# A change to a kernel

A Trainium2 kernel in Tile. Each change is traced through the code before it is run; then its result is given, and at the end why.

## The inputs

From the reference program:

~~~python
D_MODEL = 2048
BATCH = 1
SEQ = 512
DEPTH = 1
D_MIX = D_MODEL
GLA_HEADS = 4
GLA_DK = 64
GLA_DV = 128
GLA_GATE_RANK = 16
GLA_GATE_NORMALIZER = 16.0
HGRN_HEADS = 4
HGRN_DK = 128
HGRN_DV = 128
MLA_HEADS = 8
MLA_Q_RANK = 512
MLA_KV_RANK = 512
MLA_NOPE = 128
MLA_ROPE = 64
MLA_DV = 128
ROPE_THETA = 10000.0
D_FF = -(-8 * D_MODEL // (3 * 256)) * 256
CHUNK = 64
Q_BLOCK = 128
EPS = 1e-6
IN_SIZES = (
    GLA_HEADS * GLA_DK,
    GLA_HEADS * GLA_DK,
    GLA_HEADS * GLA_DV,
    GLA_GATE_RANK,
    GLA_HEADS * GLA_DV,
    HGRN_HEADS * HGRN_DK,
    HGRN_HEADS * HGRN_DK,
    HGRN_HEADS * HGRN_DV,
    HGRN_HEADS * HGRN_DV,
    MLA_Q_RANK,
    MLA_KV_RANK,
    MLA_ROPE,
)
D_IN = sum(IN_SIZES)
kernel_name = "hybrid_gla_hgrn2_mla_sandwich_trunk"
_first_inputs = setup_inputs
_narrow_inputs = setup_inputs
~~~

The reference program's inputs, by name, type and shape:

~~~text
x: float32 [1, 512, 2048]
positions: int32 [1, 512]
attn_pre_norm: float32 [1, 2048]
w_in: float32 [1, 2048, 4688]
gla_gate_w2: float32 [1, 16, 256]
gla_gate_b: float32 [1, 256]
gla_out_norm: float32 [1, 128]
hgrn_lb_logits: float32 [1, 512]
hgrn_out_norm: float32 [1, 128]
mla_q_norm: float32 [1, 512]
mla_wq_b: float32 [1, 512, 1536]
mla_kv_norm: float32 [1, 512]
mla_wkv_b: float32 [1, 512, 2048]
mla_out_norm: float32 [1, 1024]
w_out: float32 [1, 2048, 2048]
attn_post_norm: float32 [1, 2048]
ffn_pre_norm: float32 [1, 2048]
w_gate: float32 [1, 2048, 5632]
w_up: float32 [1, 2048, 5632]
w_down: float32 [1, 5632, 2048]
ffn_post_norm: float32 [1, 2048]
~~~

## The kernel

This version passes the check below. Parts that the changes do not touch are left out, as marked.

~~~python
from contextlib import ExitStack
import numpy as np
import concourse.bass as bass
import concourse.tile as tile
from concourse import mybir
F32 = mybir.dt.float32
F32R = mybir.dt.float32r
I32 = mybir.dt.int32
U8 = mybir.dt.uint8
AF = mybir.ActivationFunctionType
ALU = mybir.AluOpType
PSUM = bass.MemoryType.PSUM
P = 128
S = 512
D = 2048
KT = D // P
DFF = 5632
FT = DFF // P
EPS = 1e-6
NTT = S // P
NU = 62
NMIX = 15
NEXT = 22
NR = 3
NHU = 30
NEA = 8
NPRE = 26
NUNIT = FT
NLAST = 6
NWARM = 0
LEVELS = (64, 32, 16, 8, 4, 2, 1)
O_GQ, O_GK, O_GV, O_GLOW, O_GOUT = 0, 256, 512, 1024, 1040
O_HQ, O_HF, O_HI, O_HOUT = 1552, 2064, 2576, 3088
O_QC, O_KVC, O_KPE = 3600, 4112, 4624
C_PRE, C_POST, C_FFN = 0, 16, 32
C_MQ, C_MKV, C_MO = 48, 52, 56
C_GO, C_HO, C_LB, C_GB = 64, 65, 66, 70
C_INVF, C_SGN = 72, 73
NCC = 74
TWO_PI = 2.0 * np.pi
M23 = float(1.5 * 2 ** 23)
M34 = float(1.5 * 2 ** 34)
def _bits12(v):
    m, e = np.frexp(v)
    return float(np.ldexp(np.floor(m * 4096.0), e - 12))
CW1 = _bits12(TWO_PI)
CW2 = _bits12(TWO_PI - CW1)
CW3 = float(np.float32(TWO_PI - CW1 - CW2))
class Net:
    def __init__(self, tc, t, out):
        self.tc = tc
        self.nc = tc.nc
        self.t = t
        self.out = out
        self.uid = 0
    def nm(self, s):
        self.uid += 1
        return f"{s}{self.uid}"
    def u(self, dt=F32):
        return self.U.tile([P, 512], dt, tag="u", name=self.nm("u"))
    def mx(self, dt=F32):
        return self.M.tile([P, 512], dt, tag="m", name=self.nm("m"))
    def sm(self, n=4, dt=F32):
        return self.C.tile([P, 8], dt, tag="small", name=self.nm("sm"), bufs=20)[:, :n]
    def acc(self):
        return self.PA.tile([P, 512], F32, tag="acc", name=self.nm("acc"))
    def aux(self):
        return self.PX.tile([P, 512], F32, tag="aux", name=self.nm("aux"))
    def hp(self, off=40000):
        return self.tc.high_priority(off)
    def wload(self, src, n=1024):
        st = self.R.tile([P, 1024], F32, tag="ws", name=self.nm("ws"), bufs=NR)[:, :n]
        self.nc.sync.dma_start(st, src)
        return st
    def whi(self, st, n=1024):
        h = self.R.tile([P, 1024], F32R, tag="wh", name=self.nm("wh"), bufs=NR)[:, :n]
        self.nc.scalar.activation(h, st, AF.Copy)
        return h
    def wlo(self, st, h, n=1024, pool=0):
        nc = self.nc
        lo = self.R.tile([P, 1024], F32R, tag="wl", name=self.nm("wl"), bufs=NR)[:, :n]
        d = n - pool
        nc.vector.tensor_tensor(lo[:, :d], st[:, :d], h[:, :d], op=ALU.subtract)
        if pool:
            nc.gpsimd.tensor_tensor(lo[:, d:], st[:, d:], h[:, d:], op=ALU.subtract)
        return lo
    def wsplit(self, src, n=1024):
        with self.hp():
            st = self.wload(src, n)
            h = self.whi(st, n)
            return h, self.wlo(st, h, n)
    def mm3(self, ps, ah, al, bh, bl, start, stop):
        mm = self.nc.tensor.matmul
        mm(ps, lhsT=ah, rhs=bh, start=start, stop=False)
        mm(ps, lhsT=ah, rhs=bl, start=False, stop=False)
        mm(ps, lhsT=al, rhs=bh, start=False, stop=stop)
    def split(self, src, hi=None, lo=None, alloc=None):
        alloc = alloc or self.u
        hi = alloc(F32R) if hi is None else hi
        lo = alloc(F32R) if lo is None else lo
        self.nc.scalar.activation(hi, src, AF.Copy)
        self.nc.vector.tensor_tensor(lo, src, hi, op=ALU.subtract)
        return hi, lo
    def gemm_fm(self, w, blk, xs, evac, ps=None):
        nk = len(xs)
        ps = ps or [self.acc(), self.acc()]
        for kc in range(nk // 4):
            wh, wl = self.wsplit(w[blk, kc])
            for k4 in range(4):
                k = kc * 4 + k4
                xh, xl = xs[k]
                for c in range(2):
                    sl = slice(k4 * 256 + c * P, k4 * 256 + (c + 1) * P)
                    self.mm3(ps[c], wh[:, sl], wl[:, sl], xh, xl, k == 0, k == nk - 1)
        with self.hp():
            for c in range(2):
                evac(c, ps[c])
    def gemm_tm(self, w, blk, xs, evac):
        nk = len(xs)
        ps = [self.acc() for _ in range(NTT)]
        for kc in range(nk // 2):
            wh, wl = self.wsplit(w[blk, kc])
            for k2 in range(2):
                k = kc * 2 + k2
                xh, xl = xs[k]
                ws = slice(k2 * 512, (k2 + 1) * 512)
                for tt in range(NTT):
                    ts = slice(tt * P, (tt + 1) * P)
                    self.mm3(ps[tt], xh[:, ts], xl[:, ts], wh[:, ws], wl[:, ws],
                             k == 0, k == nk - 1)
        with self.hp():
            for tt in range(NTT):
                evac(tt, ps[tt])
    def rstd(self, ss, n, cols, eng=None):
        nc = self.nc
        eng = eng or nc.vector
        v = self.sm(cols)
        nc.vector.tensor_scalar(v, ss, 1.0 / n, EPS, op0=ALU.mult, op1=ALU.add)
        ii = self.sm(cols, I32)
        nc.vector.tensor_scalar(ii, v.bitcast(I32), 1, None, op0=ALU.logical_shift_right)
        y = self.sm(cols)
        nc.vector.tensor_scalar(y.bitcast(I32), ii, -1.0, 1597463007.0,
                                op0=ALU.mult, op1=ALU.add)
        w = self.sm(cols)
        eng.tensor_scalar(v, v, -0.5, None, op0=ALU.mult)
        for _ in range(3):
            eng.tensor_tensor(w, y, y, op=ALU.mult)
            eng.tensor_tensor(w, w, v, op=ALU.mult)
            if eng is nc.vector:
                eng.scalar_tensor_tensor(y, w, 1.5, y, op0=ALU.add, op1=ALU.mult)
            else:
                eng.tensor_scalar(w, w, 1.5, None, op0=ALU.add)
                eng.tensor_tensor(y, y, w, op=ALU.mult)
        return y
    def colsum(self, sqs, ps=None):
        ps = self.aux()[:, :NTT] if ps is None else ps
        for tt in range(NTT):
            for i, sq in enumerate(sqs):
                self.nc.tensor.matmul(ps[:, tt:tt + 1], lhsT=sq[:, tt * P:(tt + 1) * P],
                                      rhs=self.one, start=i == 0, stop=i == len(sqs) - 1)
        return ps
    def bcast(self, r):
        ps = self.aux()
        for tt in range(NTT):
            self.nc.tensor.matmul(ps[:, tt * P:(tt + 1) * P],
                                  lhsT=r[:, tt:tt + 1].broadcast_to([P, P]),
                                  rhs=self.ident, start=True, stop=True)
        return ps
    def colrms(self, sqs, n):
        return self.rstd(self.colsum(sqs), n, NTT)
    def run(self, ctx):
        tc, nc, t = self.tc, self.nc, self.t
        E = ctx.enter_context
        self.C = E(tc.tile_pool(name="cst", bufs=1))
        self.R = E(tc.tile_pool(name="ring", bufs=1))
        self.U = E(tc.tile_pool(name="uni", bufs=NU))
        self.PA = E(tc.tile_pool(name="pacc", bufs=4, space=PSUM))
        self.PX = E(tc.tile_pool(name="paux", bufs=4, space=PSUM))
        nc.scalar.preload_act_table_set("natural_log_exp_and_others")
        self.consts()
        with tc.tile_pool(name="mix", bufs=NMIX) as self.M:
            c = lambda shape, dt, name: self.M.tile(shape, dt, name=name, bufs=1)
            self.rmask = c([P, 512], F32, "rmask")
            self.causal = c([P, 640], F32, "causal")
            self.w2 = c([P, 256], F32, "w2")
            self.rbx = c([P, 512], F32, "rbx")
            self.kph = c([P, 512], F32R, "kph")
            self.kpl = c([P, 512], F32R, "kpl")
            self.mixer()
        with tc.tile_pool(name="ec", bufs=1, reuse_waits="tile") as self.EC:
            self.wout()
        with tc.tile_pool(name="ext", bufs=NEXT, reuse_waits="tile") as self.M:
            self.down()
    def consts(self):
        nc, t = self.nc, self.t
        c = lambda shape, dt, name: self.C.tile(shape, dt, name=name)
        self.col = c([P, NCC], F32, "col")
        with self.hp():
            nc.sync.dma_start(self.col, t["cols"])
        self.ident = c([P, P], F32, "ident")
        nc.scalar.dma_start(self.ident, t["ident"])
        self.one = c([P, 1], F32, "one")
        nc.gpsimd.memset(self.one, 1.0)
        self.lmask = c([P, 7 * 64], U8, "lmask")
    def g(self, i):
        return self.col[:, i:i + 1]
    def load_xk(self, k):
        nc, t = self.nc, self.t
        with self.hp():
            st = self.mx()
            nc.sync.dma_start(st, t["xT"][k])
            xh, xl = self.u(F32R), self.u(F32R)
            nc.scalar.activation(xh, st, AF.Copy, scale=self.g(C_PRE + k))
            nc.vector.scalar_tensor_tensor(xl, st, self.g(C_PRE + k), xh,
                                           op0=ALU.mult, op1=ALU.subtract)
            self.x.append((xh, xl))
        if k == 0:
            self.xss = st
            nc.scalar.activation(st, st, AF.Square)
        else:
            nc.scalar.activation(st, st, AF.Square)
            (nc.vector if k % 2 else nc.gpsimd).tensor_tensor(self.xss, self.xss, st, op=ALU.add)
    def wfirst(self, src):
        nc = self.nc
        r = [self.R.tile([P, 1024], dt, tag=tag, name=self.nm(tag), bufs=NR)
             for dt, tag in ((F32, "ws"), (F32R, "wh"), (F32R, "wl"))]
        for k in range(4):
            st, h, lo = (v[:, k * 256:(k + 1) * 256] for v in r)
            with self.hp():
                nc.sync.dma_start(st, src[:, k * 256:(k + 1) * 256])
                nc.scalar.activation(h, st, AF.Copy)
                nc.vector.tensor_tensor(lo, st, h, op=ALU.subtract)
            self.load_xk(k)
        return r[1], r[2]
    def first_blocks(self, w, evac):
        nc, t = self.nc, self.t
        self.x = []
        wz = self.mx(F32R)
        nc.vector.memset(wz.bitcast(F32), 0.0)
        wp = self.aux()
        for i in range(NWARM):
            nc.tensor.matmul(wp, lhsT=wz[:, :P], rhs=wz, start=True, stop=True)
        ps = [[self.acc(), self.acc()] for _ in range(2)]
        for kc in range(KT // 4):
            for b in range(2):
                if kc == 0 and b == 0:
                    wh, wl = self.wfirst(w[b, kc])
                else:
                    wh, wl = self.wsplit(w[b, kc])
                if b == 1 and kc < 3:
                    for k in range(kc * 4 + 4, kc * 4 + 8):
                        self.load_xk(k)
                for k4 in range(4):
                    k = kc * 4 + k4
                    xh, xl = self.x[k]
                    for c in range(2):
                        sl = slice(k4 * 256 + c * P, k4 * 256 + (c + 1) * P)
                        self.mm3(ps[b][c], wh[:, sl], wl[:, sl], xh, xl, k == 0, k == KT - 1)
        self.rx = self.C.tile([P, NTT], F32, name="rx")
        with self.hp():
            nc.vector.tensor_copy(self.rx, self.colrms([self.xss], D))
            nc.scalar.copy(self.rbx, self.bcast(self.rx))
        for b in range(2):
            for c in range(2):
                evac(c, ps[b][c])
        lm = self.mx(I32)[:, :7 * 64]
        nc.sync.dma_start(lm, t["lmask"])
        nc.vector.tensor_copy(self.lmask, lm)
        nc.sync.dma_start(self.rmask, t["rmask"])
        nc.sync.dma_start(self.causal, t["causal"])
        nc.sync.dma_start(self.w2[64:80, :], t["w2"])
    def mixer(self):
        nc, t = self.nc, self.t
        wf, wt = t["wf"], t["wt"]
        def scaled(dst, fn=None, mul=None):
            def ev(c, ps):
                o = self.u()
                dst.append(o)
                if mul is None:
                    nc.vector.tensor_tensor(o, ps, self.rbx, op=ALU.mult)
                else:
                    nc.vector.scalar_tensor_tensor(o, ps, mul, self.rbx,
                                                   op0=ALU.mult, op1=ALU.mult)
                if fn is not None:
                    nc.scalar.activation(o, o, fn)
            return ev
        def tokmaj(dst, fn=AF.Copy):
            def ev(tt, ps):
                o = self.u()
                dst.append(o)
                nc.scalar.activation(o, ps, fn, scale=self.rx[:, tt:tt + 1])
            return ev
        hf, hq, hi, gk, gq, gv, qc, kvc = ([] for _ in range(8))
        self.first_blocks(wf, scaled(hf))
        for b in range(2, 4):
            self.gemm_fm(wf, b, self.x, scaled(hq, AF.Silu))
        self.gemm_tm(wt, 0, self.x, tokmaj(hi))
        self.prep_lb()
        y = [None] * 16
        done = []
        def hgrn(h):
            k, b = self.hgrn_prep(h, hf[h])
            yield
            yield from self.gla_group(hq[h], k, b, 1.0, [(hi, h, 0, P, 4 + h)], done)
        def gla(p):
            b = self.gla_prep(p, kpe)
            yield
            yield from self.gla_group(gq[p], gk[p], b, 1.0 / 16.0,
                                      [(gv, 2 * p, 0, 64, 2 * p),
                                       (gv, 2 * p + 1, 64, 128, 2 * p + 1)], done)
        def weave(*gens):
            gens = list(gens)
            while gens:
                for g in list(gens):
                    if next(g, 0) == 0:
                        gens.remove(g)
        weave(hgrn(0), hgrn(1))
        weave(hgrn(2), hgrn(3))
        kpe = self.low80()
        self.gemm_fm(wf, 4, self.x, scaled(gk))
        self.gemm_fm(wf, 5, self.x, scaled(gq, None, 0.125))
        self.gemm_tm(wt, 1, self.x, tokmaj(gv))
        self.qz = [self.u() for _ in range(4)]
        self.nqz = 0
        for z in self.qz:
            nc.gpsimd.memset(z, 0.0)
        weave(gla(0), gla(1))
        del self.qz
        for b in range(6, 8):
            self.gemm_fm(wf, b, self.x, scaled(qc))
        for b in range(8, 10):
            self.gemm_fm(wf, b, self.x, scaled(kvc))
        self.rope_tables()
        self.rope_k(kpe)
        self.lat_norm(qc, C_MQ)
        self.lat_norm(kvc, C_MKV)
        gates = {}
        for b in (3, 2):
            gates[b] = []
            self.gemm_tm(wt, b, self.x, tokmaj(gates[b], AF.Silu))
        del self.x
        kvn = [self.split(x) for x in kvc]
        qn = [self.split(x) for x in qc]
        def finish():
            for idx, o, r in done:
                sg = gates[2 + idx // 4]
                hs = slice(idx % 4 * P, (idx % 4 + 1) * P)
                for c in range(NTT):
                    cs = slice(c * P, (c + 1) * P)
                    nc.vector.scalar_tensor_tensor(o[:, cs], o[:, cs], r[:, c:c + 1],
                                                   sg[c][:, hs], op0=ALU.mult, op1=ALU.mult)
                y[idx] = o
        self.finish = finish
        self.mla(qn, kvn, y)
        self.y = y
        self.wps2 = {b: [self.aux(), self.aux()] for b in range(2)}
        for kc in range(2, 4):
            for b in range(2):
                self.wout_chunk(y, b, kc, self.wps2[b])
    def prep_lb(self):
        nc = self.nc
        lg = self.col[:, C_LB:C_LB + 4]
        c = lambda n: self.C.tile([P, 4], F32, name=n)
        e, lb, self.lba, self.lbc, self.lbn = c("lbe"), c("lbv"), c("lba"), c("lbc"), c("lbn")
        nc.vector.tensor_tensor(e, lg, lg, op=ALU.subtract)
        nc.scalar.activation(e, e, AF.Exp)
        nc.vector.reciprocal(lb, e)
        nc.vector.tensor_tensor(e, e, lb, op=ALU.mult)
        nc.vector.tensor_tensor(lb, e, e, op=ALU.subtract)
        nc.vector.tensor_scalar(self.lba, lb, 1e-18, None, op0=ALU.max)
        nc.scalar.activation(self.lba, self.lba, AF.Ln)
        nc.vector.tensor_scalar(e, lb, 0.0, -1e30, op0=ALU.is_le, op1=ALU.mult)
        nc.vector.tensor_tensor(self.lba, self.lba, e, op=ALU.add)
        nc.scalar.activation(self.lbc, lb, AF.Ln, scale=-1.0, bias=1.0)
        nc.vector.tensor_scalar(self.lbn, self.lba, -1.0, None, op0=ALU.mult)
    def softlog(self, src, bias=0.0):
        nc = self.nc
        l = self.mx()
        nc.scalar.activation(l, src, AF.Abs, bias=bias)
        nc.scalar.activation(l, l, AF.Exp, scale=-1.0)
        nc.scalar.activation(l, l, AF.Ln, bias=1.0)
        return l
    def scan(self, lg):
        b = self.mx()
        self.nc.vector.tensor_tensor_scan(b, self.rmask, lg, 0.0, op0=ALU.mult, op1=ALU.add)
        return b
    def hgrn_prep(self, h, x):
        nc = self.nc
        l = self.softlog(x)
        nc.vector.scalar_tensor_tensor(x, x, 0.0, l, op0=ALU.min, op1=ALU.subtract)
        nc.vector.tensor_scalar(x, x, self.lbc[:, h:h + 1], None, op0=ALU.add)
        l2 = self.softlog(x, self.lbn[:, h:h + 1])
        nc.vector.scalar_tensor_tensor(l, x, self.lba[:, h:h + 1], l2, op0=ALU.max, op1=ALU.add)
        b = self.scan(l)
        nc.scalar.activation(x, l, AF.Exp)
        nc.vector.tensor_scalar(x, x, -1.0, 1.0, op0=ALU.mult, op1=ALU.add)
        return x, b
    def low80(self):
        nc, t = self.nc, self.t
        ps = self.acc()
        for kc in range(2):
            wh, wl = self.wsplit(t["w80"][kc], 640)
            for k8 in range(8):
                k = kc * 8 + k8
                sl = slice(k8 * 80, (k8 + 1) * 80)
                self.mm3(ps[:80, :], wh[:, sl], wl[:, sl], *self.x[k], k == 0, k == KT - 1)
        o = self.u()
        with self.hp():
            nc.vector.tensor_tensor(o[:80], ps[:80], self.rbx[:80], op=ALU.mult)
        return o
    def gla_prep(self, p, low):
        nc = self.nc
        ps = self.aux()
        nc.tensor.matmul(ps, lhsT=self.w2[64:80, p * P:(p + 1) * P], rhs=low[64:80, :],
                         start=True, stop=True)
        z = self.mx()
        nc.scalar.activation(z, ps, AF.Identity, bias=self.g(C_GB + p))
        l = self.softlog(z)
        nc.vector.scalar_tensor_tensor(z, z, 0.0, l, op0=ALU.min, op1=ALU.subtract)
        return self.scan(z)
    def gla_group(self, q, k, b, esc, heads, done):
        nc = self.nc
        mm = nc.tensor.matmul
        nh = len(heads)
        A = []
        for (_, _, p0, p1, _) in heads:
            ps = self.aux()
            for c in range(NTT):
                cs = slice(c * P, (c + 1) * P)
                mm(ps[:, cs], lhsT=k[p0:p1, cs], rhs=q[p0:p1, cs], start=True, stop=True)
            a = self.mx()
            nc.vector.tensor_tensor(
                a.rearrange("p (c i) -> p c i", c=NTT), ps.rearrange("p (c i) -> p c i", c=NTT),
                self.ident.rearrange("p (o i) -> p o i", o=1).broadcast_to([P, NTT, P]),
                op=ALU.mult)
            A.append(a)
        pair = nh == 2
        kts = [self.mx(), self.mx()]
        for li, s in enumerate(LEVELS):
            nb = S // (2 * s)
            v3 = lambda ap: ap.rearrange("p (n t s) -> p n t s", n=nb, t=2)
            bv = v3(b)
            ref = bv[:, :, 0, s - 1:s].broadcast_to([P, nb, s])
            d = self.mx()
            dv = v3(d)
            nc.vector.tensor_tensor(dv[:, :, 1, :], bv[:, :, 1, :], ref, op=ALU.subtract)
            if s > 1:
                nc.vector.tensor_tensor(dv[:, :, 0, :], ref, bv[:, :, 0, :], op=ALU.subtract)
                nc.scalar.activation(d, d, AF.Exp, scale=esc)
                kt = kts[li % 2]
            else:
                nc.scalar.activation(dv[:, :, 1, :], dv[:, :, 1, :], AF.Exp, scale=esc)
                kt = k
            if li < 2:
                nc.gpsimd.tensor_tensor(kt, k, d, op=ALU.mult)
            elif s > 1:
                nc.gpsimd.tensor_tensor(v3(kt)[:, :, 0, :], v3(k)[:, :, 0, :], dv[:, :, 0, :],
                                        op=ALU.mult)
            m = P - s
            if pair:
                qt = self.qz[self.nqz % len(self.qz)]
                self.nqz += 1
                for h in range(2):
                    hs = slice(64 * h, 64 * h + 64)
                    c3 = lambda ap: ap[hs].rearrange("p (c n) s -> p c n s", c=NTT)
                    nc.vector.tensor_tensor(
# ... lines 467 to 474 left out
            else:
                qt = self.M.tile([P, 256], F32, tag="qt", name=self.nm("qt"), bufs=4)
# ... lines 477 to 505 left out
        for c in range(3):
            nc.tensor.transpose(ps[:, c * P:(c + 1) * P], d[:, c * P:(c + 1) * P], self.ident)
        kt = self.mx()
        nc.scalar.copy(kt[:, :n3], ps[:, :n3])
# ... lines 510 to 543 left out
    def rope_tables(self):
# ... lines 545 to 547 left out
        V = nc.vector
# ... lines 549 to 565 left out
    def rope(self, x, p1, y):
        nc = self.nc
        xs = self.mx()
        for b in range(0, p1, 64):
            nc.scalar.copy(xs[b:b + 32], x[b + 32:b + 64])
            nc.scalar.copy(xs[b + 32:b + 64], x[b:b + 32])
        nc.gpsimd.tensor_tensor(xs[:p1], xs[:p1], self.sinT[:p1], op=ALU.mult)
        nc.vector.tensor_tensor(y[:p1], x[:p1], self.cosT[:p1], op=ALU.mult)
        nc.vector.tensor_tensor(y[:p1], y[:p1], xs[:p1], op=ALU.add)
    def rope_k(self, low):
        nc = self.nc
        y = self.mx()
        self.rope(low, 64, y)
        nc.scalar.copy(y[64:128], y[0:64])
        self.split(y, self.kph, self.kpl)
# ... lines 581 to 593 left out
    def mla(self, qn, kvn, y):
# ... lines 595 to 603 left out
                def ev_v(tt, ps):
                    o = self.u()
                    nc.scalar.copy(o, ps)
                    v.append(o)
# ... lines 608 to 661 left out
        def transp(s, nk):
            pt = self.aux()
            for c in range(0, nk, P):
                nc.tensor.transpose(pt[:, c:c + P], s[:, c:c + P], self.ident)
            pT = self.mx()
            nc.scalar.copy(pT[:, :nk], pt[:, :nk])
            return pT
# ... lines 669 to 695 left out
        NUN = 8 * NTT
# ... lines 697 to 710 left out
    def wout_chunk(self, y, b, kc, ps, ts=slice(0, S)):
        wh, wl = self.wsplit(self.t["wo"][b, kc])
        for k4 in range(4):
            k = kc * 4 + k4
            yh, yl = y[k]
            for c in range(2):
                sl = slice(k4 * 256 + c * P, k4 * 256 + (c + 1) * P)
                self.mm3(ps[c][:, ts], wh[:, sl], wl[:, sl], yh[:, ts], yl[:, ts],
                         k % 8 == 0, k % 8 == 7)
    def wout_pre(self, y):
        nc = self.nc
        for i in range(8):
            ps = self.aux()
            for c in range(NTT):
                cs = slice(c * P, (c + 1) * P)
                nc.tensor.transpose(ps[:, cs], y[i][:, cs], self.ident)
            gain = self.g(C_GO if i < 4 else C_HO)
            hi, lo = self.u(F32R), self.u(F32R)
# ... lines 729 to 736 left out
    def wout(self):
# ... lines 738 to 740 left out
        with ExitStack() as ea:
            self.M = ea.enter_context(tc.tile_pool(name="ea", bufs=NEA, reuse_waits="tile"))
# ... lines 743 to 753 left out
    def ev(self):
        return self.EC.tile([P, 256], F32, tag="ev", name=self.nm("ev"), bufs=5)
    def gv(self):
        return self.EC.tile([P, 512], F32, tag="g", name=self.nm("g"), bufs=4)
    def bridge(self, q01, ea):
        tc, nc, t, y = self.tc, self.nc, self.t, self.y
        H = (slice(0, 256), slice(256, 512))
        tt_ = nc.vector.tensor_tensor
        x2d, hd, pcd = t["x2d"], t["hd"], t["pcd"]
        ss = self.C.tile([P, 16], F32, name="ss2")
# ... lines 764 to 766 left out
        hq = lambda: self.M.tile([P, 256], F32, tag="hq", name=self.nm("hq"), bufs=12)
        rm = [self.EC.tile([P, 256], F32, name=f"rm{i}") for i in range(2)]
        r2 = [self.EC.tile([P, 256], F32, name=f"r2{i}") for i in range(2)]
        def at(d, i, f, *args):
            d.setdefault(i, []).append((f, args))
        def ocolsum():
            rs["o"] = self.colsum([self.ssum])
        def orstd():
            rs["o"] = self.rstd(rs["o"], 1024, NTT)
        def obcast():
            rs["o"] = self.bcast(rs["o"])
        def ocopy():
            self.rbm = self.u()
            nc.scalar.copy(self.rbm, rs["o"])
        def ofix(k):
            m, q = self.ms[k], q01[k // 2][k % 2]
            nc.gpsimd.tensor_tensor(q, q, self.rbm, op=ALU.mult)
            nc.gpsimd.tensor_tensor(m, m, q, op=ALU.add)
            sq = mss if k == 0 else q
            nc.scalar.activation(sq, m, AF.Square)
            if k:
                nc.gpsimd.tensor_tensor(mss, mss, sq, op=ALU.add)
        def wout_mm(b, kc, hf):
            def f(wh, wl):
                if kc % 2 == 0:
                    al = self.aux if kc else self.acc
                    ps[b, hf, kc // 2] = al()[:, :256], al()[:, :256]
                p = ps[b, hf, kc // 2]
                for k4 in range(4):
                    k = kc * 4 + k4
                    yh, yl = y[k]
                    for c in range(2):
                        sl = slice(k4 * 256 + c * P, k4 * 256 + (c + 1) * P)
                        self.mm3(p[c], wh[:, sl], wl[:, sl], yh[:, H[hf]], yl[:, H[hf]],
                                 k % 8 == 0, k % 8 == 7)
            return f
        def evac(b, hf):
            if hf == 0:
                self.ms += [self.u(), self.u()]
            m = [self.ms[2 * b + c][:, H[hf]] for c in range(2)]
            for c in range(2):
                tt_(m[c], ps[b, hf, 1][c], self.rbm[:, H[hf]], op=ALU.mult)
            for c in range(2):
                tt_(m[c], m[c], ps[b, hf, 0][c], op=ALU.add)
            sqs[b, hf] = []
            for c in range(2):
                sq = hq()
                nc.scalar.activation(sq, self.ms[2 * b + c][:, H[hf]], AF.Square)
                if b < 7:
                    nc.gpsimd.tensor_tensor(mss[:, H[hf]], mss[:, H[hf]], sq, op=ALU.add)
                sqs[b, hf].append(sq)
        def colsum(hf):
            p = self.aux()
            for i in range(2):
                tt = 2 * hf + i
                ws = [mss[:, tt * P:(tt + 1) * P]]
                ws += [q[:, i * P:(i + 1) * P] for q in sqs[7, hf]]
                for j, wq in enumerate(ws):
                    nc.tensor.matmul(p[:, i:i + 1], lhsT=wq, rhs=self.one,
                                     start=j == 0, stop=j == len(ws) - 1)
            rs[hf] = p[:, :2]
        def rstd(hf):
            rs[hf] = self.rstd(rs[hf], D, 2)
        def bcast(hf):
            p = self.aux()
            for i in range(2):
                nc.tensor.matmul(p[:, i * P:(i + 1) * P],
                                 lhsT=rs[hf][:, i:i + 1].broadcast_to([P, P]),
                                 rhs=self.ident, start=True, stop=True)
            rs[hf] = p[:, :256]
        def rcopy(dst, hf):
            nc.scalar.copy(dst[hf], rs[hf])
        xr = {}
        def xload(hf, k):
            xr[k] = hq()
            nc.sync.dma_start(xr[k], t["xT"][k][:, H[hf]])
        def xk(hf, k):
            m, x = self.ms[k][:, H[hf]], xr.pop(k)
            nc.vector.scalar_tensor_tensor(m, m, self.g(C_POST + k), rm[hf],
                                           op0=ALU.mult, op1=ALU.mult)
            nc.gpsimd.tensor_tensor(m, x, m, op=ALU.add)
        trp = {}
        def tr(kq, tt):
            p = trp[kq, tt] = self.aux()
            for k4 in range(4):
                nc.tensor.transpose(p[:, k4 * P:(k4 + 1) * P],
                                    self.ms[kq * 4 + k4][:, tt * P:(tt + 1) * P], self.ident)
        def trout(kq, tt):
            p = trp.pop((kq, tt))
            o, q = self.mx(), self.mx()
            nc.scalar.copy(o, p)
            nc.sync.dma_start(x2d[tt, kq], o)
            nc.scalar.activation(q, o, AF.Square, accum_out=ss[:, 4 * tt + kq:4 * tt + kq + 1])
        def rstd2(hf):
            r = self.sm(2)
            nc.vector.reduce_sum(r, ss[:, 8 * hf:8 * hf + 8].rearrange("p (t k) -> p t k", t=2),
                                 axis=mybir.AxisListType.X)
            rs[hf] = self.rstd(r, D, 2)
        A = {n: [None] * 8 for n in ("A11", "A12", "A22", "S1", "S2", "S3", "S4")}
        def asplit(n, k, x):
            a = A[n][k] = self.u(F32R)
            nc.scalar.activation(a[:, :256], x, AF.Copy)
            at(pre_, cur[0] + 1, tt_, a[:, 256:], x, a[:, :256], ALU.subtract)
        def uk(hf, k):
            m = self.ms[k][:, H[hf]]
            nc.vector.scalar_tensor_tensor(m, m, self.g(C_FFN + k), r2[hf],
                                           op0=ALU.mult, op1=ALU.mult)
            if hf == 0:
                asplit(("A11", "A12")[k // 8], k % 8, m)
# ... lines 876 to 896 left out
        def tmp():
            return self.EB.tile([P, 1024], F32, tag="wt", name=self.nm("wt"), bufs=4)
        def tdiff(u, o, a, b):
            d = un[u]
            d[o] = tmp()
            tt_(d[o], d[a], d[b], op=ALU.subtract)
        def early(u, n):
            if n < 3:
                un[u][SRC[n]] = self.wload(wgu[u, n - 1])
            elif n == 6:
                tdiff(u, "t2", "22", "t1")
            elif n == 7:
                tdiff(u, "t3", "22", "12")
            elif n == 3:
                tdiff(u, "t4", "t2", "21")
        def raws(u):
# ... lines 913 to 915 left out
            for q in (2, 3):
                st = self.EB.tile([P, 1024], F32, tag="wsx", name=self.nm("wsx"), bufs=3)
                nc.sync.dma_start(st, wgu[u, q])
                d["12" if q == 2 else "22"] = st
            if u < NPRE:
                d["21"] = self.wload(wgu[u, 1])
                d["p1"], d["g"] = self.ev(), self.gv()
                nc.sync.dma_start(d["p1"], pcd[u, 0])
                nc.sync.dma_start(d["g"][:, :256], pcd[u, 1])
        SRC = {1: "11", 2: "21", 6: "t2", 7: "t3", 5: "t1", 3: "22", 4: "t4"}
        KIND = {1: "A11", 2: "A12", 3: "S4", 4: "A22", 5: "S1", 6: "S2", 7: "S3"}
        def prod(u, n, pre):
            def f(wh, wl):
                cnt[0] += 1
                p = (self.acc if pre or cnt[0] % 2 else self.aux)()[:, :256]
                for k in range(8):
                    a, c = A[KIND[n]][k], slice(k * P, (k + 1) * P)
                    self.mm3(p, wh[:, c], wl[:, c], a[:, :256], a[:, 256:], k == 0, k == 7)
                un[u][n] = p
            return f
        def pevac(u, n, pre):
            d = un[u]
            p = d.pop(n)
            if n == 1:
                d["p1"] = self.ev()
                nc.scalar.copy(d["p1"], p)
                if pre:
                    nc.sync.dma_start(pcd[u, 0], d["p1"])
            elif n == 2:
                if pre:
                    tt_(d["p1"], p, d["p1"], op=ALU.add)
                    nc.sync.dma_start(pcd[u, 1], d["p1"])
                else:
                    d["g"] = self.gv()
# ... lines 950 to 965 left out
        def hout(u):
            d = un[u]
            tt_(d["v"], d["v"], d["g"], op=ALU.mult)
            nc.sync.dma_start(hd[u], d["v"])
            un[u] = None
        items = [(lambda b=b, kc=kc: self.wload(t["wo"][b, kc]), wout_mm(b, kc, hf), 256)
                 for hf in range(2) for b in range(2, 8) for kc in range(4)]
        NB = 24
# ... lines 974 to 1027 left out
        for i in range(len(items) + 2):
# ... lines 1029 to 1036 left out
            if i + 5 == npre:
                nt = npre - 2
                ea.close()
                self.EB = ea.enter_context(tc.tile_pool(name="eb", bufs=1, reuse_waits="tile"))
# ... lines 1041 to 1052 left out
    def down(self):
        nc, t = self.nc, self.t
        hs = []
        def load(k):
            h = self.u() if k < NHU else self.mx()
            nc.sync.dma_start(h, t["hd"][k])
            hs.append(h)
        for k in range(4):
            load(k)
        gr, x2 = [], {}
        def loads():
            for i in range(4):
                gr.append(self.u())
                nc.scalar.dma_start(gr[i], t["grow"][:, i * 512:(i + 1) * 512].broadcast_to([P, 512]))
            for tt in range(NTT):
                for c in range(4):
                    x2[tt, c] = self.u()
                    nc.scalar.dma_start(x2[tt, c], t["x2d"][tt, c])
        fg, ssc = {}, {}
        def evac(p, tt, ps):
            if p == 0:
                ssc[tt] = self.C.tile([P, 4], F32, name=f"ssc{tt}")
            for c in range(2):
                cc = p * 2 + c
                f = self.u()
                nc.scalar.activation(f, ps[c], AF.Square, accum_out=ssc[tt][:, cc:cc + 1])
                nc.vector.tensor_tensor(f, ps[c], gr[cc], op=ALU.mult)
                fg[tt, cc] = f
        for p in range(2):
# ... lines 1082 to 1107 left out
            for tt in range(NTT):
# ... lines 1109 to 1116 left out
                for cc in range(4):
                    nc.vector.scalar_tensor_tensor(fg[tt, cc], fg[tt, cc], r, x2[tt, cc],
                                                   op0=ALU.mult, op1=ALU.add)
                    nc.sync.dma_start(self.out[tt * P:(tt + 1) * P, cc * 512:(cc + 1) * 512],
                                      fg[tt, cc])
def _fm(w, cols=None):
    if cols is not None:
        w = w[:, cols]
    k, n = w.shape
    return np.ascontiguousarray(
        w.reshape(k // 512, 4, P, n // 256, 256).transpose(3, 0, 2, 1, 4)
    ).reshape(n // 256, k // 512, P, 1024)
def _tm(w, cols):
    w = w[:, cols]
    k, n = w.shape
    return np.ascontiguousarray(
        w.reshape(k // 256, 2, P, n // 512, 512).transpose(3, 0, 2, 1, 4)
    ).reshape(n // 512, k // 256, P, 1024)
def _r(a, n):
    return np.arange(a, a + n)
def _layout(i):
# ... lines 1138 to 1168 left out
    T = lambda n: f[n][0].reshape(-1, P).T
    invf = np.float32(10000.0) ** (-np.arange(0, 64, 2, dtype=np.float32) / np.float32(64.0))
    sgn = np.where(np.arange(P) % 64 < 32, -1.0, 1.0).astype(np.float32)
    a["cols"] = np.ascontiguousarray(np.concatenate([
        T("attn_pre_norm"), T("attn_post_norm"), T("ffn_pre_norm"), T("mla_q_norm"),
        T("mla_kv_norm"), T("mla_out_norm"), T("gla_out_norm"), T("hgrn_out_norm"),
        T("hgrn_lb_logits"), T("gla_gate_b"), np.tile(invf, 4)[:, None], sgn[:, None]], axis=1))
    a["ident"] = np.eye(P, dtype=np.float32)
    j = np.arange(P)[:, None]
    ii = np.arange(64)[None, :]
# ... lines 1179 to 1184 left out
def kernel(**inputs):
# ... lines 1186 to 1189 left out
    t = {n: nc.dram_tensor(n + "_in", v.shape, mybir.dt.from_np(v.dtype),
                           kind="ExternalInput").ap() for n, v in arrays.items()}
    for n, shape in (("x2d", (4, 4, P, 512)), ("hd", (FT, P, 512)), ("pcd", (NPRE, 2, P, 256))):
        t[n] = nc.dram_tensor(n, shape, F32, kind="Internal").ap()
    out = nc.dram_tensor("out_y", (S, D), F32, kind="ExternalOutput").ap()
# ... lines 1195 to 1199 left out
~~~

## The check

Each version is built for the chip and then run in the instruction-level simulator with its race detector on. The run must end, and the outputs must be finite and agree with the reference within bounds. A version can fail by a data race, a semaphore race, a deadlock, NaN or inf, wrong values, a read of memory that it has not written, or a refusal by the build. The simulator fills memory that was never written with NaN and refuses most reads of bytes that still belong to an earlier tile. Tile gives a tile its slot at its first write; tiles of one tag take their slots in the order in which the code first writes them, while other ready work may be reordered; a deadlock over slots is found when the kernel is built.

## Change 1, to the kernel above

~~~diff
--- before.py
+++ after.py
@@ -27,7 +27,7 @@
 NPRE = 26
 NUNIT = FT
 NLAST = 6
-NWARM = 0
+NWARM = 4
 LEVELS = (64, 32, 16, 8, 4, 2, 1)
 O_GQ, O_GK, O_GV, O_GLOW, O_GOUT = 0, 256, 512, 1024, 1040
 O_HQ, O_HF, O_HI, O_HOUT = 1552, 2064, 2576, 3088
@@ -198,7 +198,6 @@
         with self.hp():
             nc.sync.dma_start(self.col, t["cols"])
         self.ident = c([P, P], F32, "ident")
-        nc.scalar.dma_start(self.ident, t["ident"])
         self.one = c([P, 1], F32, "one")
         nc.gpsimd.memset(self.one, 1.0)
         self.lmask = c([P, 7 * 64], U8, "lmask")
@@ -226,11 +225,14 @@
              for dt, tag in ((F32, "ws"), (F32R, "wh"), (F32R, "wl"))]
         for k in range(4):
             st, h, lo = (v[:, k * 256:(k + 1) * 256] for v in r)
+            if k == 0:
+                self.load_xk(0)
             with self.hp():
                 nc.sync.dma_start(st, src[:, k * 256:(k + 1) * 256])
                 nc.scalar.activation(h, st, AF.Copy)
                 nc.vector.tensor_tensor(lo, st, h, op=ALU.subtract)
-            self.load_xk(k)
+            if k:
+                self.load_xk(k)
         return r[1], r[2]
     def first_blocks(self, w, evac):
         nc, t = self.nc, self.t
@@ -263,6 +265,7 @@
         for b in range(2):
             for c in range(2):
                 evac(c, ps[b][c])
+        nc.sync.dma_start(self.ident, t["ident"])
         lm = self.mx(I32)[:, :7 * 64]
         nc.sync.dma_start(lm, t["lmask"])
         nc.vector.tensor_copy(self.lmask, lm)
~~~

### Trace

1. The hunks.
- Hunk 1: `NWARM` goes from 0 to 4. The loop in `first_blocks` now issues four matmuls from `wz` (tag "m") into `wp` (tag "aux").
- Hunk 2: `consts` loses `nc.scalar.dma_start(self.ident, t["ident"])`. The tile `ident`, [128,128] F32 in pool "cst", stays declared.
- Hunk 3: in `wfirst`, `load_xk(0)` comes before the first weight quarter; for k = 1..3 it still follows.
- Hunk 4: `nc.sync.dma_start(self.ident, t["ident"])` is added in `first_blocks` after the evac loop and before the `lmask` load.

2. Hunk 1, operands. `wz = self.mx(F32R)` is [128,512]; `nc.vector.memset(wz.bitcast(F32), 0.0)` writes all 512 columns before the loop. Each trip runs `matmul(wp, lhsT=wz[:, :P], rhs=wz, start=True, stop=True)`: K = 128, M = 128, N = 512. The output is 512 fp32 = 2 KiB, one bank, which is within the limit the Trainium skill's PSUM page gives. Both operands are F32R and lie in SBUF, and the output is in PSUM. Is a zero written through a F32 view acceptable as F32R? Its value is exact under any rounding; the Trainium skill does not say whether a builder check looks at the writer's dtype. This stays a small open risk.

3. Hunk 1, slots. Does `wp` hold an aux slot against later users? "paux" has 4 slots; `wp` takes one at its first matmul. The four writes are on TensorE in order, and nobody reads `wp`. Its release depends only on those matmuls, which wait only for the memset. In `first_blocks` the later aux users are `colsum` and `bcast`, two more tiles, making three. No cycle. The accumulators `ps` come from the other pool, "pacc", with all 4 tiles in use, and share no live bank with `wp`. Each warm matmul starts its own group in `wp`'s bank, which no other live group shares, so no accumulation bits of another group are touched.

4. Hunk 3. Trip k = 0: `load_xk(0)` runs `st = self.mx()`, the DMA of `xT[0]`, then `xh` and `xl` with `self.g(C_PRE)`. `self.col` was loaded in `consts`, so that read is covered. `self.xss = st` is set on k = 0, before k = 1 adds into it. Next come the weight columns 0..255. Trips 1, 2, 3 load columns 256.., 512.., 768..1023, each followed by `load_xk(k)`. `self.x` gets entries 0,1,2,3 in order, once each. The weight tiles use tags ws/wh/wl and the x tiles use m/u, so the swap makes no wait on the same tag. The later loads begin at `kc * 4 + 4` = 4, so no index is loaded twice. This closes.

5. Hunks 2 and 4: who writes `ident` before its first read? The users of `self.ident` are `bcast`, `gla_group`, `tr`, `transp` and `wout_pre`. The earliest in code order has to be found. `first_blocks` contains, after the kc loop:
`nc.vector.tensor_copy(self.rx, self.colrms([self.xss], D))`
`nc.scalar.copy(self.rbx, self.bcast(self.rx))`.
`colrms` uses `colsum`, whose `rhs=self.one` is set by the gpsimd memset, and then `rstd`, with no `ident`. `bcast` runs, for tt = 0..3, `matmul(ps[:, tt*P:(tt+1)*P], lhsT=r[:, tt:tt+1].broadcast_to([P, P]), rhs=self.ident, ...)`. That is a read of all 128x128 elements of `ident`.

6. Where does the write stand? The new DMA follows `for b in range(2): for c in range(2): evac(c, ps[b][c])`, which itself follows the `bcast` call. In program order the four broadcast matmuls read first and the DMA writes second. Could the scheduler put the DMA ahead? Dependencies are tracked from traced order, so this pair is a write after a read: the DMA must wait for the matmuls. Nor does the high priority of `hp()` turn a read into a dependent of a later write. No schedule provides the identity in time.

7. Does anything else write `ident`? `consts` now only declares it, and no other printed line before `bcast` writes it. At the read the tile has had no first write and so has no data of its own; the bytes are unwritten or without a slot. If execution went on, NaN in `ident` would pass through `ps` into `rbx` and every scaled evac, but the read comes before that.

8. Later readers: `gla_group`, reached through `weave(hgrn(0), hgrn(1))`, follows the DMA in code and is ordered after it. The added DMA has matching shape [128,128] F32 and the sync queue is legal. Only the `bcast` in `first_blocks` is uncovered.

9. Weighing. The reordered loads and the warm matmuls close, apart from the small F32R question. The read of `self.ident` in `bcast` before any write is certain on every schedule and is met first. The forecast is a failure by a read of memory never written; a builder refusal of the same read, or NaN, is the less likely label.

Verdict before the run: it reads memory that it has not written, or goes out of bounds (chance of passing: 2 in 100).

### Result

The version read memory that it had not written, or went out of bounds.

~~~text
RuntimeError: Attempt to read data for sbuf tensor ident_73 (id: 7) accessed memory that's uninitialized
~~~

## Trying a fix

Steps 5 to 7 of the trace found this fault: the message's `ident_73` is the `ident` tile, still unwritten when the four `bcast` matmuls in `first_blocks` read it. The repair must put its load, kept late and on the sync queue, before that call.

~~~diff
--- before.py
+++ after.py
@@ -259,4 +259,5 @@
                         sl = slice(k4 * 256 + c * P, k4 * 256 + (c + 1) * P)
                         self.mm3(ps[b][c], wh[:, sl], wl[:, sl], xh, xl, k == 0, k == KT - 1)
+        nc.sync.dma_start(self.ident, t["ident"])
         self.rx = self.C.tile([P, NTT], F32, name="rx")
         with self.hp():
@@ -266,5 +267,4 @@
             for c in range(2):
                 evac(c, ps[b][c])
-        nc.sync.dma_start(self.ident, t["ident"])
         lm = self.mx(I32)[:, :7 * 64]
         nc.sync.dma_start(lm, t["lmask"])
~~~

The DMA now precedes every printed read of `ident`, so the broadcast matmuls depend on it and receive all 128 columns. The tile and its space are unchanged, and the load needs no result of `bcast`, so no slot cycle is added. The warm matmuls take one of 4 aux slots and free it without a reader. What remains is a second fault hidden by the first, in the warm matmuls or in lines left out; that weighs little. Chance of passing: 93 in 100.

The patched version passed the check.

The pass confirms that the identity load now comes before its first reader; nothing was run on a chip. The patch cures the fault and keeps the load late, on the sync queue. It gives up only the load's place behind the evacuations, so `bcast` now waits for it. Restoring the line in `consts` would also do, but would undo that part of the change. No run tested the warm matmuls or the reordered loads alone.

## Why change 1 failed

The deciding rule, stated by the check, is that bytes must be written before they are read. Tile takes its dependencies from the traced order, so a write traced after a read cannot feed it. In the original kernel the load in `consts` protected these lines. A chip would be harmed too (not run): the matmuls would multiply by whatever SBUF held, and `rbx` would be wrong unless those bytes happened to hold the identity.

The trace in hindsight. The forecast was right, and for the real cause. Step 5 found the read in `bcast`, and step 6 decided the case by placing the write after it. The doubt in step 2, whether a zero written through `wz.bitcast(F32)` is acceptable as F32R, is settled for this check: the patched version keeps that line and the four warm matmuls. The reordered `load_xk(0)` and the aux slot of `wp` also stand in the patched version, so steps 3 and 4 reach the right result for this check.

To carry over. When the load of a constant tile is moved later, follow every helper called before its new place, such as `bcast` here, and confirm that none reads the tile; in Tile a write traced after a read does not feed that read.
